# RWKV recurrence in `rw_recur`: how the per-chunk state and intra-chunk products are grouped into matmuls and PSUM banks

A Trainium2 kernel in Tile, reviewed for correctness before it was run.

## The reference

~~~python
import math
import jax, jax.numpy as jnp
from jax import lax
import numpy as np
D_MODEL = 2048
BATCH = 1
SEQ = 256
DEPTH = 1
W_RWKV = D_MODEL // 4
HEAD_DIM_RWKV = 64
N_HEADS_RWKV = W_RWKV // HEAD_DIM_RWKV
LORA_DECAY = 64
LORA_ICLR = 64
LORA_VRES = 32
LORA_GATE = 128
RWKV_GN_EPS = 64e-5
W_GDN = D_MODEL // 4
HEAD_DIM_GDN = 128
N_HEADS_GDN = W_GDN // HEAD_DIM_GDN
CONV_WIDTH = 4
GDN_CHUNK = 64
W_DIFF = D_MODEL // 2
HEAD_DIM_DIFF = 64
N_HEADS_DIFF = W_DIFF // (2 * HEAD_DIM_DIFF)
Q_BLOCK = 128
RWKV_COLS = 3 * W_RWKV + LORA_DECAY + LORA_ICLR + LORA_GATE
GDN_COLS = 4 * W_GDN + 2 * N_HEADS_GDN
DIFF_COLS = 3 * W_DIFF
N_IN = RWKV_COLS + GDN_COLS + DIFF_COLS
MIX_WIDTH = W_RWKV + W_GDN + W_DIFF
FFN_HIDDEN = -(-8 * D_MODEL // (3 * 256)) * 256
NORM_EPS = 1e-6
kernel_name = "hybrid_rwkv7_gdn_diffattn_block"
def rms_norm(x, w, eps=NORM_EPS):
    xf = x.astype(jnp.float32)
    y = xf * lax.rsqrt(jnp.mean(xf * xf, axis=-1, keepdims=True) + eps)
    return (y * w.astype(jnp.float32)).astype(x.dtype)
def l2_normalize(x, eps=NORM_EPS):
    xf = x.astype(jnp.float32)
    return xf * lax.rsqrt(jnp.sum(xf * xf, axis=-1, keepdims=True) + eps)
def token_shift(x):
    return jnp.pad(x, ((0, 0), (1, 0), (0, 0)))[:, :-1]
def causal_depthwise_conv(x, w):
    k, c = w.shape
    return lax.conv_general_dilated(
        x, w[:, None, :].astype(x.dtype), window_strides=(1,), padding=[(k - 1, 0)],
        dimension_numbers=("NWC", "WIO", "NWC"), feature_group_count=c)
def wkv7_scan(r, decay, k, v, a, b):
    bsz, _, h, n = r.shape
    def step(s, inp):
        r_t, w_t, k_t, v_t, a_t, b_t = inp
        sa = jnp.einsum("bhij,bhj->bhi", s, a_t)
        s = s * w_t[:, :, None, :] + sa[..., None] * b_t[:, :, None, :] + v_t[..., None] * k_t[:, :, None, :]
        return s, jnp.einsum("bhij,bhj->bhi", s, r_t)
    xs = tuple(jnp.moveaxis(t, 1, 0) for t in (r, decay, k, v, a, b))
    _, ys = lax.scan(step, jnp.zeros((bsz, h, n, n), jnp.float32), xs)
    return jnp.moveaxis(ys, 0, 1)
def rwkv7_time_mix(p, v_first, w0, w_lora_b, a0, a_lora_b, g_lora_b, k_k, k_a, r_k,
                   ln_w, ln_b, v0, v_lora_b):
    bsz, t, _ = p.shape
    h, n, wd = N_HEADS_RWKV, HEAD_DIM_RWKV, W_RWKV
    r = p[..., 0:wd]
    k = p[..., wd:2 * wd]
    v = p[..., 2 * wd:3 * wd]
    o = 3 * wd
    xw = p[..., o:o + LORA_DECAY]
    o += LORA_DECAY
    xa = p[..., o:o + LORA_ICLR]
    o += LORA_ICLR
    xg = p[..., o:o + LORA_GATE]
    w_log = -jax.nn.softplus(-(w0 + jnp.tanh(xw) @ w_lora_b)) - 0.5
    if v0 is None:
        v_first = v
    else:
        xv = p[..., RWKV_COLS:]
        v = v + (v_first - v) * jax.nn.sigmoid(v0 + xv @ v_lora_b)
    a = jax.nn.sigmoid(a0 + xa @ a_lora_b)
    g = jax.nn.sigmoid(xg) @ g_lora_b
    heads = lambda z: z.reshape(bsz, t, h, n).astype(jnp.float32)
    kk = l2_normalize(heads(k * k_k))
    k = k * (1.0 + (a - 1.0) * k_a)
    rh, kh, vh, ah = heads(r), heads(k), heads(v), heads(a)
    decay = jnp.exp(-jnp.exp(heads(w_log)))
    y = wkv7_scan(rh, decay, kh, vh, -kk, kk * ah)
    mean = jnp.mean(y, axis=-1, keepdims=True)
    var = jnp.mean(jnp.square(y - mean), axis=-1, keepdims=True)
    y = (y - mean) * lax.rsqrt(var + RWKV_GN_EPS)
    y = y * ln_w.reshape(h, n).astype(jnp.float32) + ln_b.reshape(h, n).astype(jnp.float32)
    bonus = jnp.sum(rh * kh * r_k.astype(jnp.float32), axis=-1, keepdims=True) * vh
    out = (y + bonus).reshape(bsz, t, wd).astype(p.dtype) * g
    return out, v_first
def gated_delta_rule_chunked(q, k, v, g, beta):
    bsz, t, h, dk = q.shape
    dv = v.shape[-1]
    c = GDN_CHUNK
    nc = t // c
    ch4 = lambda z: z.reshape(bsz, nc, c, h, z.shape[-1]).transpose(0, 3, 1, 2, 4)
    ch3 = lambda z: z.reshape(bsz, nc, c, h).transpose(0, 3, 1, 2)
    q, k, v = ch4(q * dk ** -0.5), ch4(k), ch4(v)
    g, beta = ch3(g), ch3(beta)
    gc = jnp.cumsum(g, axis=-1)
    idx = jnp.arange(c)
    causal = idx[:, None] >= idx[None, :]
    strict = idx[:, None] > idx[None, :]
    decay = jnp.exp(jnp.where(causal, gc[..., :, None] - gc[..., None, :], -jnp.inf))
    kb = k * beta[..., None]
    m = jnp.where(strict, jnp.einsum("bhnik,bhnjk->bhnij", kb, k) * decay, 0.0)
    lhs = jnp.eye(c, dtype=jnp.float32) + m
    rhs = jnp.concatenate([v * beta[..., None], kb * jnp.exp(gc)[..., None]], axis=-1)
    sol = lax.linalg.triangular_solve(lhs, rhs, left_side=True, lower=True, unit_diagonal=True)
    u, w = sol[..., :dv], sol[..., dv:]
    attn = jnp.einsum("bhnik,bhnjk->bhnij", q, k) * decay
    q_dec = q * jnp.exp(gc)[..., None]
    k_dec = k * jnp.exp(gc[..., -1:] - gc)[..., None]
    g_last = jnp.exp(gc[..., -1])
    def step(s, inp):
        u_c, w_c, q_c, k_c, a_c, gl = inp
        v_new = u_c - jnp.einsum("bhck,bhkv->bhcv", w_c, s)
        o = jnp.einsum("bhck,bhkv->bhcv", q_c, s) + jnp.einsum("bhcj,bhjv->bhcv", a_c, v_new)
        s = s * gl[..., None, None] + jnp.einsum("bhck,bhcv->bhkv", k_c, v_new)
        return s, o
    xs = tuple(jnp.moveaxis(z, 2, 0) for z in (u, w, q_dec, k_dec, attn, g_last))
    _, o = lax.scan(step, jnp.zeros((bsz, h, dk, dv), jnp.float32), xs)
    return o.transpose(1, 0, 3, 2, 4).reshape(bsz, t, h, dv)
def gated_deltanet(p, conv_w, a_log, dt_bias, norm_w):
    bsz, t, _ = p.shape
    h, d, wd = N_HEADS_GDN, HEAD_DIM_GDN, W_GDN
    qkv = jax.nn.silu(causal_depthwise_conv(p[..., :3 * wd], conv_w))
    z = p[..., 3 * wd:4 * wd].reshape(bsz, t, h, d)
    a = p[..., 4 * wd:4 * wd + h].astype(jnp.float32)
    b = p[..., 4 * wd + h:4 * wd + 2 * h].astype(jnp.float32)
    q = l2_normalize(qkv[..., :wd].reshape(bsz, t, h, d))
    k = l2_normalize(qkv[..., wd:2 * wd].reshape(bsz, t, h, d))
    v = qkv[..., 2 * wd:].reshape(bsz, t, h, d).astype(jnp.float32)
    beta = jax.nn.sigmoid(b)
    g = -jnp.exp(a_log.astype(jnp.float32)) * jax.nn.softplus(a + dt_bias.astype(jnp.float32))
    o = gated_delta_rule_chunked(q, k, v, g, beta).astype(p.dtype)
    o = rms_norm(o, norm_w) * jax.nn.silu(z)
    return o.reshape(bsz, t, wd)
def differential_attention(p, q_norm_w, k_norm_w, lq1, lk1, lq2, lk2, subln_w, lambda_init):
    bsz, t, _ = p.shape
    h, d, wd = N_HEADS_DIFF, HEAD_DIM_DIFF, W_DIFF
    q = rms_norm(p[..., :wd].reshape(bsz, t, h, 2, d), q_norm_w)
    k = rms_norm(p[..., wd:2 * wd].reshape(bsz, t, h, 2, d), k_norm_w)
    v = p[..., 2 * wd:3 * wd].reshape(bsz, t, h, 2 * d)
    f32 = jnp.float32
    lam = (jnp.exp(jnp.sum(lq1.astype(f32) * lk1.astype(f32)))
           - jnp.exp(jnp.sum(lq2.astype(f32) * lk2.astype(f32))) + lambda_init)
    scale = d ** -0.5
    outs = []
    for i in range(t // Q_BLOCK):
        s0 = i * Q_BLOCK
        end = s0 + Q_BLOCK
        s = jnp.einsum("bqhmd,bkhmd->bhmqk", q[:, s0:end], k[:, :end]).astype(f32) * scale
        mask = jnp.arange(end)[None, :] <= (s0 + jnp.arange(Q_BLOCK))[:, None]
        prob = jax.nn.softmax(jnp.where(mask, s, -jnp.inf), axis=-1)
        pdiff = prob[:, :, 0] - lam * prob[:, :, 1]
        outs.append(jnp.einsum("bhqk,bkhe->bqhe", pdiff.astype(v.dtype), v[:, :end]))
    o = jnp.concatenate(outs, axis=1)
    o = rms_norm(o, subln_w) * (1.0 - lambda_init)
    return o.reshape(bsz, t, wd)
def setup_inputs(seed: int = 0) -> dict:
    key = jax.random.key(seed)
    ks = iter(jax.random.split(key, 48))
    nrm = lambda shape, scale: scale * jax.random.normal(next(ks), shape, jnp.float32)
    uni = lambda shape, lo, hi: jax.random.uniform(next(ks), shape, jnp.float32, lo, hi)
    L, Lv, D = DEPTH, DEPTH - 1, D_MODEL
    dt = jnp.exp(uni((L, N_HEADS_GDN), math.log(1e-3), math.log(1e-1)))
    return {
        "x": nrm((BATCH, SEQ, D), 1.0),
        "attn_norm_w": 1.0 + nrm((L, D), 0.02),
        "w_in": nrm((L, D, N_IN), D ** -0.5),
        "w_vres_a": nrm((Lv, D, LORA_VRES), D ** -0.5),
        "mu_rwkv": uni((L, RWKV_COLS), 0.0, 1.0),
        "mu_vres": uni((Lv, LORA_VRES), 0.0, 1.0),
        "rwkv_w0": uni((L, W_RWKV), -5.0, 1.0),
        "rwkv_w_lora_b": nrm((L, LORA_DECAY, W_RWKV), 0.5 * LORA_DECAY ** -0.5),
        "rwkv_a0": nrm((L, W_RWKV), 0.5),
        "rwkv_a_lora_b": nrm((L, LORA_ICLR, W_RWKV), 0.5 * LORA_ICLR ** -0.5),
        "rwkv_g_lora_b": nrm((L, LORA_GATE, W_RWKV), LORA_GATE ** -0.5),
        "rwkv_v0": nrm((Lv, W_RWKV), 0.5),
        "rwkv_v_lora_b": nrm((Lv, LORA_VRES, W_RWKV), 0.5 * LORA_VRES ** -0.5),
        "rwkv_k_k": 0.85 + nrm((L, W_RWKV), 0.02),
        "rwkv_k_a": 1.0 + nrm((L, W_RWKV), 0.02),
        "rwkv_r_k": nrm((L, N_HEADS_RWKV, HEAD_DIM_RWKV), 0.1),
        "rwkv_ln_w": 1.0 + nrm((L, W_RWKV), 0.02),
        "rwkv_ln_b": nrm((L, W_RWKV), 0.02),
        "gdn_conv_w": nrm((L, CONV_WIDTH, 3 * W_GDN), CONV_WIDTH ** -0.5),
        "gdn_A_log": jnp.log(uni((L, N_HEADS_GDN), 1.0, 16.0)),
        "gdn_dt_bias": dt + jnp.log(-jnp.expm1(-dt)),
        "gdn_norm_w": 1.0 + nrm((L, HEAD_DIM_GDN), 0.02),
        "diff_q_norm_w": 1.0 + nrm((L, HEAD_DIM_DIFF), 0.02),
        "diff_k_norm_w": 1.0 + nrm((L, HEAD_DIM_DIFF), 0.02),
        "diff_lambda_q1": nrm((L, HEAD_DIM_DIFF), 0.1),
        "diff_lambda_k1": nrm((L, HEAD_DIM_DIFF), 0.1),
        "diff_lambda_q2": nrm((L, HEAD_DIM_DIFF), 0.1),
        "diff_lambda_k2": nrm((L, HEAD_DIM_DIFF), 0.1),
        "diff_subln_w": 1.0 + nrm((L, 2 * HEAD_DIM_DIFF), 0.02),
        "w_out": nrm((L, MIX_WIDTH, D), MIX_WIDTH ** -0.5),
        "ffn_norm_w": 1.0 + nrm((L, D), 0.02),
        "w_ffn_in": nrm((L, D, 2 * FFN_HIDDEN), D ** -0.5),
        "w_ffn_out": nrm((L, FFN_HIDDEN, D), FFN_HIDDEN ** -0.5),
    }
def reference(x, attn_norm_w, w_in, w_vres_a, mu_rwkv, mu_vres, rwkv_w0, rwkv_w_lora_b,
              rwkv_a0, rwkv_a_lora_b, rwkv_g_lora_b, rwkv_v0, rwkv_v_lora_b, rwkv_k_k,
              rwkv_k_a, rwkv_r_k, rwkv_ln_w, rwkv_ln_b, gdn_conv_w, gdn_A_log, gdn_dt_bias,
              gdn_norm_w, diff_q_norm_w, diff_k_norm_w, diff_lambda_q1, diff_lambda_k1,
              diff_lambda_q2, diff_lambda_k2, diff_subln_w, w_out, ffn_norm_w, w_ffn_in,
              w_ffn_out):
    v_first = None
    for l in range(DEPTH):
        h = rms_norm(x, attn_norm_w[l])
        if l == 0:
            w_proj, mu = w_in[l], mu_rwkv[l]
        else:
            w_proj = jnp.concatenate([w_in[l], w_vres_a[l - 1]], axis=1)
            mu = jnp.concatenate([mu_rwkv[l], mu_vres[l - 1]])
        p = h @ w_proj
        p_rw = p[..., :RWKV_COLS] if l == 0 else jnp.concatenate([p[..., :RWKV_COLS], p[..., N_IN:]], axis=-1)
        p_rw = p_rw + (token_shift(p_rw) - p_rw) * mu
        p_gdn = p[..., RWKV_COLS:RWKV_COLS + GDN_COLS]
        p_diff = p[..., RWKV_COLS + GDN_COLS:N_IN]
        if l == 0:
            y_rw, v_first = rwkv7_time_mix(
                p_rw, None, rwkv_w0[l], rwkv_w_lora_b[l], rwkv_a0[l], rwkv_a_lora_b[l],
                rwkv_g_lora_b[l], rwkv_k_k[l], rwkv_k_a[l], rwkv_r_k[l], rwkv_ln_w[l],
                rwkv_ln_b[l], None, None)
        else:
            y_rw, _ = rwkv7_time_mix(
                p_rw, v_first, rwkv_w0[l], rwkv_w_lora_b[l], rwkv_a0[l], rwkv_a_lora_b[l],
                rwkv_g_lora_b[l], rwkv_k_k[l], rwkv_k_a[l], rwkv_r_k[l], rwkv_ln_w[l],
                rwkv_ln_b[l], rwkv_v0[l - 1], rwkv_v_lora_b[l - 1])
        y_gdn = gated_deltanet(p_gdn, gdn_conv_w[l], gdn_A_log[l], gdn_dt_bias[l], gdn_norm_w[l])
        lambda_init = 0.8 - 0.6 * math.exp(-0.3 * l)
        y_diff = differential_attention(
            p_diff, diff_q_norm_w[l], diff_k_norm_w[l], diff_lambda_q1[l], diff_lambda_k1[l],
            diff_lambda_q2[l], diff_lambda_k2[l], diff_subln_w[l], lambda_init)
        mixed = jnp.concatenate([y_rw, y_gdn, y_diff], axis=-1)
        x = x + mixed @ w_out[l]
        h = rms_norm(x, ffn_norm_w[l])
        gate, up = jnp.split(h @ w_ffn_in[l], 2, axis=-1)
        x = x + (jax.nn.silu(gate) * up) @ w_ffn_out[l]
    return x
_first_inputs = setup_inputs
def setup_inputs(seed=0):
    import zlib
    import numpy as np
    out = dict(_first_inputs(seed))
    spreads = {}
    factors = {'rwkv_w_lora_b': 7.939,
     'rwkv_k_k': 8.0,
     'rwkv_k_a': 8.0,
     'rwkv_ln_w': 8.0,
     'rwkv_ln_b': 8.0,
     'gdn_norm_w': 8.0,
     'diff_q_norm_w': 7.195,
     'diff_k_norm_w': 6.194,
     'diff_lambda_q1': 6.286,
     'diff_lambda_k1': 8.0,
     'diff_subln_w': 5.589,
     'ffn_norm_w': 4.371}
    for name, (base, spread) in spreads.items():
        noise = np.random.default_rng([zlib.crc32(name.encode()), seed]).standard_normal(out[name].shape)
        drawn = base * np.exp(spread * noise) if base else spread * noise
        out[name] = __import__('jax').numpy.asarray(drawn.astype(out[name].dtype))
    for name, factor in factors.items():
        out[name] = (out[name] * factor).astype(out[name].dtype)
    return out
_narrow_inputs = setup_inputs
def setup_inputs(seed=0):
    out = dict(_narrow_inputs(seed))
    wider = {'rwkv_k_k': 12.0,
     'rwkv_k_a': 3.65,
     'rwkv_ln_w': 5.2,
     'rwkv_ln_b': 5.35,
     'gdn_norm_w': 4.43,
     'diff_subln_w': 3.35}
    for name, times in wider.items():
        mean = out[name].mean()
        out[name] = (mean + times * (out[name] - mean)).astype(out[name].dtype)
    return out
_drawn_inputs = setup_inputs
def setup_inputs(seed=0):
    import zlib
    import numpy as np
    out = dict(_drawn_inputs(seed))
    spreads = {}
    factors = {}
    for name, (base, spread) in spreads.items():
        noise = np.random.default_rng([zlib.crc32(name.encode()), seed]).standard_normal(out[name].shape)
        drawn = base * np.exp(spread * noise) if base else spread * noise
        out[name] = __import__('jax').numpy.asarray(drawn.astype(out[name].dtype))
    for name, factor in factors.items():
        out[name] = (out[name] * factor).astype(out[name].dtype)
    return out
~~~

## The kernel before

This version passed the check below.

Parts that the change does not touch are left out, as marked.

~~~python
from contextlib import ExitStack
import numpy as np
import concourse.bass as bass
import concourse.tile as tile
from concourse import mybir
F32 = mybir.dt.float32
F32R = mybir.dt.float32r
AF = mybir.ActivationFunctionType
ALU = mybir.AluOpType
AX = mybir.AxisListType
PSUM = bass.MemoryType.PSUM
P = 128
T = 256
D = 2048
KT = D // P
H_RW, N_RW = 8, 64
H_G = 4
H_D = 8
FFN = 5632
NH = FFN // P
COL_RW = 0
COL_G = 1792
COL_D = 3848
EPS = 1e-6
GN_EPS = 64e-5
CDEC = float(np.exp(-0.5))
OSPLIT = 8
TOKB = 4
NORM_AT = 8
AY = 2
WARM = 5
TILES = {"raw": 2, "hi": 4, "lo": 4}
FIRST = 8
GROUPS = (1, 2, 2, 2, 2, 2)
SEVEN = (0, 2, 4, 6)
START = ((0, 1), (1, 1)) + tuple((k, 2) for k in range(2, 16, 2))
SET_NLE = "natural_log_exp_and_others"
SET_SIG = "sigmoid_and_others"
SET_SILU = "silu_and_others"
VCOLS = {}
# ... lines 41 to 50 left out
NV = _vec_layout()
CCOLS = {}
def _constants():
# ... lines 54 to 73 left out
    add("eps", np.tile(np.array([[EPS, GN_EPS, np.log(P ** -0.5)]]), (P, 1)))
    return np.ascontiguousarray(np.concatenate(parts, 1))
CONST = _constants()
EYE32 = np.ascontiguousarray(np.tile(np.eye(32, dtype=np.float32).reshape(1, 32, 32), (64, 1, 1)))
class Queue:
    def __init__(self, tc, eng):
        self.tc, self.eng, self.on, self.last = tc, eng, False, None
    def __getattr__(self, name):
        call = getattr(self.eng, name)
        def queued(*a, **kw):
            r = call(*a, **kw)
            ins = getattr(r, "ins", r)
            if self.on:
                if self.last is not None:
                    self.tc.add_manual_dep(
# ... lines 89 to 94 left out
class Acts:
# ... lines 96 to 98 left out
    def _dep(self, frm, to):
        self.tc.add_manual_dep(
# ... lines 101 to 119 left out
def trunk(tc, A, out, dbg=None):
    nc = tc.nc
    V, S, G, TE = Queue(tc, nc.vector), Queue(tc, nc.scalar), nc.gpsimd, Queue(tc, nc.tensor)
# ... lines 123 to 126 left out
    def pool(name, bufs=1, side="left", space=None):
# ... lines 128 to 130 left out
        cm = tc.tile_pool(name=name, bufs=bufs, **kw)
# ... lines 132 to 142 left out
    def mmbank():
        return mm_pool.tile([P, 512], F32, tag="mm", name=nm("mm"))
    def rwbank():
        return rw_ps.tile([P, 512], F32, tag="rw", name=nm("rw"))
    tog = [0, 0]
    def gdbank(i=None):
# ... lines 149 to 151 left out
        return gd_ps.tile([P, 512], F32, tag=f"gd{i}", name=nm("gd"))
    def anybank():
        tog[0] ^= 1
        return rwbank() if tog[0] else gdbank()
    ident = pc.tile([P, P], F32, name="ident")
    pc.tile([P, 8], F32, name="gap0")
    vec = pc.tile([P, NV], F32, name="vec")
# ... lines 159 to 164 left out
    drv = pc.tile([P, 64], F32, name="drv")
# ... lines 166 to 169 left out
    ones1 = pc.tile([P, P], F32R, name="ones1")
    rst = pc.tile([P, 12], F32, name="rst")
    rs1, lnr1, rsq64, ss2, rs2 = rst[:, 0:2], rst[:, 2:4], rst[:, 4:6], rst[:, 6:8], rst[:, 8:10]
    ssq = pc.tile([P, 8], F32, name="ssq")
# ... lines 174 to 176 left out
    LA = 3
# ... lines 178 to 184 left out
    def fetch_upto(i):
        while state["fetched"] <= min(i, len(units) - 1):
# ... lines 187 to 189 left out
            if u < 2 * len(START):
                raw = p_x.tile([P, 1024], F32, tag="raw", name=nm("raw"), bufs=FIRST + 1)
            else:
                raw = p_raw.tile([P, 1024], F32, tag="raw", name=nm("raw"))
# ... lines 194 to 199 left out
    def stage_upto(i):
        fetch_upto(min(i + FIRST - LA, 2 * len(START) - 1))
        fetch_upto(i)
        while state["next"] <= min(i, len(units) - 1):
# ... lines 204 to 206 left out
            hi = p_hi.tile([P, 1024], F32R, tag="hi", name=nm("hi"))
            lo = p_lo.tile([P, 1024], F32R, tag="lo", name=nm("lo"))
            r, h, l = raws.pop(u), hi[:, :nk * n], lo[:, :nk * n]
            S.copy(h, r)
            V.tensor_tensor(l, r, h.bitcast(F32), op=ALU.subtract)
            staged[u] = (h.rearrange("p (k c) -> p k c", c=n), l.rearrange("p (k c) -> p k c", c=n))
# ... lines 213 to 241 left out
    def advance(gen):
        if gen not in jobs:
            return False
        try:
            next(gen)
            return True
        except StopIteration:
            jobs.remove(gen)
            return False
    def finish(gen):
        while gen in jobs:
# ... lines 253 to 256 left out
    def after(first, then):
        first, then = getattr(first, "ins", first), getattr(then, "ins", then)
        act._dep(then, first)
    def products(banks, ul, i, xs, n=512, parts=False):
        u, k0, nk = ul[i]
        wh, wl = take(u)
# ... lines 263 to 267 left out
        for t, k, p_ in seq:
            seen[t] += 1
            xh, xl = xs(k0 + k)
            state["mm"] = TE.matmul(banks[t][:, 0:n], lhsT=(xl if p_ == 1 else xh)[:, t * P:(t + 1) * P],
                                    rhs=(wl if p_ == 2 else wh)[:, k, :], start=(i == 0 and seen[t] == 1),
                                    stop=(i == len(ul) - 1 and seen[t] == 3 * nk))
    def proj(ul, xs):
        banks = [mmbank(), mmbank()]
# ... lines 276 to 286 left out
    hTh = p_hT.tile([P, KT, T], F32R, name="hTh")
    hTl = p_hT.tile([P, KT, T], F32R, name="hTl")
    cm_l, p_l = pool("lora")
    loras = p_l.tile([P, 2, 512], F32, name="loras")
    lora, glora = loras[:, 0, :], loras[:, 1, :]
    xs1 = p_l.tile([P, T], F32, name="xs1")
    cst = p_l.tile([P, 1152], F32, name="cst")
# ... lines 294 to 299 left out
    V.memset(xs1, 0.0)
    b = rwbank()
    for _ in range(WARM):
        TE.matmul(b[:, 0:T], lhsT=xs1[:, 0:P], rhs=xs1, start=True, stop=True)
    nc.scalar.dma_start(vec, A["vecs"])
    act.window(SET_NLE)
    def load_x():
        xTs = {}
        def fetch_x(q):
            if q < len(START):
                k0, n = START[q]
                xTs[q] = p_x.tile([P, 2, T], F32, tag="xT", name=nm("xT"), bufs=FIRST // 2 + 1)
# ... lines 312 to 315 left out
        for q, (k0, n) in enumerate(START):
            fetch_x(q + FIRST // 2)
            xT = xTs.pop(q)
            xsq = p_x.tile([P, 2, T], F32, tag="xsq", name=nm("xsq"), bufs=2)
# ... lines 320 to 338 left out
    def first_norm():
        b = rwbank()
        for t in range(2):
            after(state["mm"], TE.matmul(b[:, 2 * t:2 * t + 2], lhsT=xs1[:, t * P:(t + 1) * P],
# ... lines 343 to 357 left out
        V.tensor_scalar(negA, negA, -1.0, None, op0=ALU.mult)
        b = rwbank()
        after(state["mm"], TE.matmul(b[:, 0:2], lhsT=C("ones"), rhs=lamt[:, 0:2], start=True, stop=True))
        act(lamt[:, 2:4], b[:, 0:2], AF.Exp)
# ... lines 362 to 377 left out
    sgx = p_l.tile([P, T], F32, tag="xs1", name="sgx")
    bon = prq.tile([P, 4, T], F32, name="bon")
    Yt = prq.tile([P, 2, 512], F32, name="Yt")
    cm_rw, pr = pool("rwp")
    KKR = pr.tile([P, 4, 4, 2, 64], F32, name="KKR")
    AH = pr.tile([P, 4, 2, 4, 128], F32, name="AH")
    KBt = pr.tile([P, 3, 4, 128], F32, name="KBt")
    VU = pr.tile([P, 4, 8, 64], F32, name="VU")
    XT = pr.tile([P, 32, 64], F32, name="XT")
    Pm = pr.tile([P, 32, 32], F32, name="Pm")
# ... lines 388 to 391 left out
    Sbd = pr.tile([P, 4, 128], F32, name="Sbd")
    PC = pr.tile([P, 4, 4], F32, name="PC")
    stmp = pr.tile([P, 4, 64], F32, name="stmp")
    cm_re, pe = pool("rwe", side="right")
    rT = pe.tile([P, 4, T], F32, name="rT")
    kT = pe.tile([P, 4, T], F32, name="kT")
    vT = pe.tile([P, 4, T], F32, name="vT")
    cs = pe.tile([P, 4, T], F32, name="cs")
    Pr = pe.tile([P, 4, 4, 65], F32, name="Pr")
    Pi = pe.tile([P, 4, T], F32, name="Pi")
    aT = pe.tile([P, 4, T], F32, name="aT")
    kk = pe.tile([P, 4, T], F32, name="kk")
    tmp4 = pe.tile([P, 4, T], F32, name="tmp4")
    KB = pe.tile([P, 4, 4, 2, 64], F32, name="KB")
# ... lines 406 to 410 left out
    G.memset(Pr[:, :, :, 0:1], 1.0)
    G.memset(VU[64:128], 0.0)
    G.memset(Sbd, 0.0)
    G.memset(XT[96:128, :, 0:32], 0.0)
    def tokens(banks, n=512):
        res = []
        for t in range(2):
            tk = p_tok.tile([P, 512], F32, tag="tok", name=nm("tok"), bufs=TOKB)
# ... lines 419 to 432 left out
    def v16(t):
        return t.rearrange("p a (c t) -> p (a c) t", t=64)
    KKRv = KKR.rearrange("p a c s t -> p (a c) s t")
    def forward_sub(n, fill, drain, Fa, Fx, Ft, per):
        scr = tc.dram_tile([n, 32, 32], F32, name=nm("scr"))
# ... lines 438 to 454 left out
        yield
    AHf = AH.rearrange("p c a h t -> p (c a h) t")
    def fill_rw(scr):
        for bl in range(2):
# ... lines 459 to 464 left out
    def rw_lora(toks):
        act.window(SET_SIG)
        b = turned(toks, 0, rwbank())
        shift_evac(b, 0, 12, xwa)
        shift_evac(b, 1, 13, xg)
        act(th[0:64], xwa[0:64], AF.Tanh)
        act(sgx, xg, AF.Sigmoid)
        yield
        for m, (rows, rhs, bias, dst) in enumerate(((slice(0, 64), th, "w0", cs), (slice(64, 128), xwa, "a0", aT))):
            for i in range(2):
                b = rwbank()
                for j in range(2):
                    ct = 2 * i + j
                    TE.matmul(b[:, j * T:(j + 1) * T], lhsT=lora[rows, ct * P:(ct + 1) * P], rhs=rhs[rows],
                              start=True, stop=True)
                for j in range(2):
# ... lines 481 to 489 left out
    def rw_k(toks):
        for i in range(2):
            b = turned(toks, i, rwbank())
            for j in range(2):
                ct = 2 * i + j
# ... lines 495 to 497 left out
        for i in range(2):
            b = rwbank()
            k2 = kk[:, 2 * i:2 * i + 2, :].rearrange("p a t -> p (a t)")
            TE.matmul(b, lhsT=C("blk"), rhs=k2, start=True, stop=True)
# ... lines 502 to 518 left out
    def rw_r(toks):
        for i in range(2):
            b = turned(toks, i, rwbank())
            for j in range(2):
                shift_evac(b, j, 2 * i + j, rT[:, 2 * i + j, :])
# ... lines 524 to 527 left out
                                   op0=ALU.mult, op1=ALU.mult)
        yield
        for c in range(4):
            for par in range(2):
                rows = slice(64 * par, 64 * par + 64)
                b = rwbank()
                for hp in range(4):
                    TE.matmul(b[:, hp * P:(hp + 1) * P],
                              lhsT=KB[rows, hp, c, :, :].rearrange("p s t -> p (s t)"),
                              rhs=KKR[rows, hp, c, :, :].rearrange("p s t -> p (s t)"),
                              start=True, stop=True)
                V.tensor_tensor(AH[:, c, par, :, :], b.rearrange("p (a t) -> p a t", t=P),
                                C("maskA").unsqueeze(1).to_broadcast([P, 4, P]), op=ALU.mult)
            yield
        for c in range(3):
            b = rwbank()
            for hp in range(4):
                TE.transpose(b[:, hp * P:(hp + 1) * P], KB[:, hp, c, :, :].rearrange("p s t -> p (s t)"), ident)
            S.copy(KBt[:, c, :, :], b.rearrange("p (a t) -> p a t", t=P))
            if c:
                yield
    def rw_v(toks):
        for i in range(2):
            b = turned(toks, i, rwbank())
            for j in range(2):
                shift_evac(b, j, 8 + 2 * i + j, vT[:, 2 * i + j, :])
            yield
        for i in range(2):
            b = rwbank()
            TE.matmul(b, lhsT=C("blk"), rhs=rT[:, 2 * i:2 * i + 2, :].rearrange("p a t -> p (a t)"),
                      start=True, stop=True)
            V.tensor_tensor(bon[:, 2 * i:2 * i + 2, :], b.rearrange("p (a t) -> p a t", t=T),
                            vT[:, 2 * i:2 * i + 2, :], op=ALU.mult)
        yield
        for c in range(4):
            b = rwbank()
            for hp in range(4):
                TE.transpose(b[0:64, hp * P:(hp + 1) * P], vT[:, hp, c * 64:(c + 1) * 64], ident)
            S.copy(VU[0:64, c, :, :], b[0:64, :].rearrange("p (h v) -> p h v", v=64))
            if c % 2:
                yield
        show("KKR", KKR.rearrange("p a c s t -> p (a c s t)"))
        show("AH", AH.rearrange("p a c s t -> p (a c s t)"))
        show("bon", bon.rearrange("p a t -> p (a t)"))
    def rw_recur():
        V.transpose(X11[64:96, :, :], XT[64:96, :, 0:32])
        yield
        for i in range(2):
            b = rwbank()
            for j in range(16):
                ch = 16 * i + j
                TE.matmul(b[96:128, j * 32:(j + 1) * 32], lhsT=AHf[64:96, ch, 96:128], rhs=X11[64:96, ch, :],
                          start=True, stop=True, tile_position=(64, 96))
            S.copy(Pm[96:128, 16 * i:16 * i + 16, :], b[96:128, :].rearrange("p (c t) -> p c t", t=32))
        yield
        for i in range(2):
            b = rwbank()
            for j in range(16):
                ch = 16 * i + j
                TE.matmul(b[64:96, j * 32:(j + 1) * 32], lhsT=Pm[96:128, ch, :], rhs=XT[96:128, ch, 32:64],
                          start=True, stop=True, tile_position=(96, 64))
            S.copy(XT[64:96, 16 * i:16 * i + 16, 32:64], b[64:96, :].rearrange("p (c t) -> p c t", t=32))
        show("XT", XT.rearrange("p a b -> p (a b)"))
        def hh(par, hp):
            return 2 * hp + par
        def read(c, which, rows):
            b = rwbank()
            for hp in range(4):
                if c > 0:
                    TE.matmul(b[rows, hp * P:(hp + 1) * P], lhsT=KKR[:, hp, c, which, :], rhs=Sbd[:, hp, :],
                              start=(hp == 0), stop=False, skip_group_check=True)
            for h in range(8):
                TE.matmul(b[rows, h * 64:(h + 1) * 64], lhsT=AH[:, c, h % 2, h // 2, 64 * which:64 * which + 64],
                          rhs=VU[:, c, h, :], start=(c == 0 and h == 0), stop=True, skip_group_check=True)
            return b[rows, :]
        up = slice(64, 128)
        for c in range(4):
            yield
            b = read(c, 1, up)
            RH = pr.tile([P, 8, 64], F32, tag="RH", name=nm("RH"), bufs=1)
            S.copy(RH[up], b.rearrange("p (h v) -> p h v", v=64))
            yield
            bU = rwbank()
            for h in range(8):
                TE.matmul(bU[up, h * 64:(h + 1) * 64], lhsT=XT[up, (c * 2 + h % 2) * 4 + h // 2, :],
                          rhs=RH[up, h, :], start=True, stop=True)
            S.copy(VU[up, c, :, :], bU[up, :].rearrange("p (h v) -> p h v", v=64))
            yield
            if c < 3:
                bS = rwbank()
                for h in range(8):
                    hp, par = h // 2, h % 2
                    TE.matmul(bS[64 * par:64 * par + 64, hp * 64:(hp + 1) * 64],
                              lhsT=KBt[:, c, hp, 64 * par:64 * par + 64], rhs=VU[:, c, h, :],
                              start=True, stop=True)
            rows = slice(64 * (c % 2), 64 * (c % 2) + 64)
            S.copy(Yt[rows, c // 2, :], read(c, 0, rows))
            if c < 3:
                src = bS[:, 0:256].rearrange("p (a v) -> p a v", v=64)
                for par in range(2):
                    rows = slice(64 * par, 64 * par + 64)
                    if c > 0:
                        V.tensor_tensor(stmp[rows], src[rows], Sbd[rows, :, 64 * par:64 * par + 64], op=ALU.add)
                    s_ = stmp if c > 0 else src
                    V.tensor_tensor(Sbd[rows, :, 64 * par:64 * par + 64], s_[rows],
                                    PC[rows, :, c].unsqueeze(2).to_broadcast([64, 4, 64]), op=ALU.mult)
    ready = {}
    def await_(key):
        while key not in ready:
            yield
        return ready.pop(key)
    def rw_job():
        yield from rw_k((yield from await_("rk")))
        yield from rw_lora((yield from await_("lora")))
        yield from rw_ka()
        yield from rw_r((yield from await_("rr")))
        fs = spawn(forward_sub(64, fill_rw, drain_rw, Fa, Fx, Ft, 2))
        yield from rw_v((yield from await_("rv")))
        ready["rw_v"] = True
        while fs in jobs:
            yield
        yield from rw_recur()
    ready["rk"] = tokens(banks_k)
    for t in range(2):
        S.activation(ab[:, t, :], banks_lora[t][:, 256:264], AF.Copy, scale=rs1[:, t:t + 1])
    ready["lora"] = tokens(banks_lora, 256)
    ready["rr"] = tokens(proj(plan["rr"], hx))
    ready["rv"] = tokens(proj(plan["rv"], hx))
    banks_z = proj(plan["gz"], hx)
    while "rw_v" not in ready:
        tick()
    close(cm_re)
    cm_g, pg = pool("gdn", side="right")
    qkv = pg.tile([P, 12, T], F32, name="qkv")
    zs = pg.tile([P, 2, 512], F32, name="zs")
    qg, kg, vg = qkv[:, 0:4, :], qkv[:, 4:8, :], qkv[:, 8:12, :]
    act.window(SET_SILU)
    for t in range(2):
        act(zs[:, t, :], banks_z[t], AF.Silu, scale=rs1[:, t:t + 1])
    def conv(toks, ct0):
        for i in range(2):
            yield
            b = turned(toks, i, gdbank())
            for j in range(2):
                ct = ct0 + 2 * i + j
                src = b[:, j * T:(j + 1) * T]
                acc = pg.tile([P, T], F32, tag="cacc", name=nm("cacc"), bufs=2)
                S.activation(acc, src, AF.Copy, scale=vcol("conv", 4 * ct + 3))
                for sft in (1, 2, 3):
                    V.scalar_tensor_tensor(acc[:, sft:T], src[:, 0:T - sft], vcol("conv", 4 * ct + 3 - sft),
                                           acc[:, sft:T], op0=ALU.mult, op1=ALU.add)
                act(qkv[:, ct, :], acc, AF.Silu)
    for i, name in enumerate(("gq", "gk", "gv")):
        cj = spawn(conv(tokens(proj(plan[name], hx)), 4 * i))
    finish(rwj)
    finish(cj)
    close(cm_rw)
    cm_mixrg, p_mixrg = pool("mixrg")
    mixh_a = p_mixrg.tile([P, 8, T], F32R, name="mixh_a")
    mixl_a = p_mixrg.tile([P, 8, T], F32R, name="mixl_a")
    cm_d, pd_ = pool("diff")
    cm_g2, pg2 = pool("gdn2", side="right")
    gns = pg2.tile([P, 2, 16], F32, name="gns")
    vtok = pg2.tile([P, 2, 4, 128], F32, name="vtok")
    NT = pg2.tile([P, 2, 4, 128], F32, name="NT")
    AT = pg2.tile([P, 2, 4, 128], F32, name="AT")
    ET = pg2.tile([P, 2, 4, 128], F32, name="ET")
    XG = pg2.tile([P, 8, 128], F32, name="XG")
    XN = pg2.tile([P, 8, 64], F32, name="XN")
    PG = pg2.tile([P, 8, 64], F32, name="PG")
    kdec = pg2.tile([P, 4, 128], F32, name="kdec")
    egc = pg2.tile([P, 4, 128], F32, name="egc")
    sm = pg2.tile([P, 8, 8], F32, name="sm")
    rso = pg2.tile([P, 2, 4], F32, name="rso")
    S1 = ET[:, 0, :, :]
    RG = ET[:, 1, :, :]
# ... lines 704 to 711 left out
    def rw_post():
        for t in range(2):
            y = Yt[:, t, :].rearrange("p (h v) -> p h v", v=64)
            mean, var = gns[:, t, 0:8], gns[:, t, 8:16]
            V.tensor_reduce(mean, y, axis=AX.X, op=ALU.add)
            V.tensor_scalar(mean, mean, -1.0 / 64.0, None, op0=ALU.mult)
            V.tensor_tensor(y, y, mean.unsqueeze(2).to_broadcast([P, 8, 64]), op=ALU.add)
            sq = p_mixrg.tile([P, 512], F32, tag="sq", name=nm("sq"), bufs=1)
            act(sq, Yt[:, t, :], AF.Square)
            V.tensor_reduce(var, sq.rearrange("p (h v) -> p h v", v=64), axis=AX.X, op=ALU.add)
            rsq(var, var, scale=1.0 / 64.0, bias=gneps_c)
            V.tensor_tensor(y, y, var.unsqueeze(2).to_broadcast([P, 8, 64]), op=ALU.mult)
            yield
        for i in range(2):
            yield
            b = turned([Yt[:, t, :] for t in range(2)], i, rwbank())
            y2 = p_mixrg.tile([P, 512], F32, tag="y2", name=nm("y2"), bufs=1)
            for j in range(2):
# ... lines 730 to 732 left out
            V.tensor_tensor(y2, y2, bon[:, 2 * i:2 * i + 2, :].rearrange("p a t -> p (a t)"), op=ALU.add)
            b = rwbank()
            for j in range(2):
                ct = 2 * i + j
# ... lines 737 to 740 left out
            ml = mixl_a[:, 2 * i:2 * i + 2, :].rearrange("p a t -> p (a t)")
            S.copy(mh, y2)
            V.tensor_tensor(ml, y2, mh.bitcast(F32), op=ALU.subtract)
    def gdn_front():
# ... lines 745 to 754 left out
        def squares(i):
            sq = pg2.tile([P, 512], F32, tag="gsq", name=nm("gsq"), bufs=2)
            sqh = pg2.tile([P, 512], F32R, tag="gsqh", name=nm("gsqh"), bufs=1)
            sql = pg2.tile([P, 512], F32R, tag="gsql", name=nm("gsql"), bufs=1)
            act(sq, qkv[:, 2 * i:2 * i + 2, :].rearrange("p a t -> p (a t)"), AF.Square)
            S.copy(sqh, sq)
            V.tensor_tensor(sql, sq, sqh.bitcast(F32), op=ALU.subtract)
            return sq, sqh, sql
        def l2(i, sqs):
            sq, sqh, sql = sqs
            x2 = qkv[:, 2 * i:2 * i + 2, :].rearrange("p a t -> p (a t)")
            b = gdbank()
            TE.matmul(b, lhsT=ones1, rhs=sqh, start=True, stop=False)
            TE.matmul(b, lhsT=ones1, rhs=sql, start=False, stop=True)
            rsq(sq, b, b2=lnsc_c if i < 2 else None)
            V.tensor_tensor(x2, x2, sq, op=ALU.mult)
        sq = squares(2)
        yield
        b = gdbank()
        TE.matmul(b[:, 0:8], lhsT=C("triu"), rhs=ggf, start=True, stop=True)
        V.tensor_copy(gcf, b[:, 0:8])
# ... lines 776 to 780 left out
        for c in range(2):
            yield
            b = gdbank()
            for h in range(4):
                TE.matmul(b[:, h * P:(h + 1) * P], lhsT=gg[:, c, h:h + 1].to_broadcast([P, P]), rhs=C("triu"),
# ... lines 786 to 800 left out
        for c in range(2):
            yield
            cs_ = slice(c * P, (c + 1) * P)
            b = gdbank()
            for h in range(4):
                TE.matmul(b[:, h * P:(h + 1) * P], lhsT=kg[:, h, cs_], rhs=kg[:, h, cs_], start=True, stop=True)
# ... lines 807 to 810 left out
        def fill_g(scr):
            for bl in range(4):
                r = slice(32 * bl, 32 * bl + 32)
                nc.scalar.dma_start(scr[8 * bl:8 * bl + 8].rearrange("c s t -> s c t"), NTf[r, :, r])
        def drain_g(scr2):
            for bl in range(4):
                r = slice(32 * bl, 32 * bl + 32)
                nc.scalar.dma_start(XG[r, :, r], scr2[8 * bl:8 * bl + 8].rearrange("c s t -> s c t"))
        v32 = lambda t: t.rearrange("p a t -> p (a t)").rearrange("p (a b) -> p a b", b=32)
        fs = forward_sub(32, fill_g, drain_g, v32(qkv[0:32, 0:4, :]), v32(qkv[0:32, 8:12, :]),
                         ET[0:32].rearrange("p c h t -> p (c h t)"), 2)
        for c in range(2):
            cs_ = slice(c * P, (c + 1) * P)
            b = gdbank()
            for h in range(4):
                TE.matmul(b[:, h * P:(h + 1) * P], lhsT=kg[:, h, cs_], rhs=qg[:, h, cs_], start=True, stop=True)
            V.tensor_tensor(AT[:, c, :, :], b.rearrange("p (h t) -> p h t", t=P), ET[:, c, :, :], op=ALU.mult)
            b = gdbank()
            for h in range(4):
                TE.transpose(b[:, h * P:(h + 1) * P], vg[:, h, cs_], ident)
            S.copy(vtok[:, c, :, :], b.rearrange("p (h t) -> p h t", t=P))
            yield
        b = gdbank()
        for h in range(4):
            TE.transpose(b[:, h * P:(h + 1) * P], kg[:, h, 0:P], ident)
# ... lines 836 to 841 left out
    def gdn_final():
# ... lines 843 to 847 left out
        for r in (0, 64):
            b = gdbank()
            for ch in range(8):
                TE.matmul(b[r + 32:r + 64, ch * 32:(ch + 1) * 32], lhsT=NTf[r:r + 32, ch, r + 32:r + 64],
                          rhs=XN[r:r + 32, ch, 0:32], start=True, stop=True, tile_position=(r, r + 32))
            S.copy(PG[r + 32:r + 64, :, 0:32], b[r + 32:r + 64, 0:256].rearrange("p (c t) -> p c t", t=32))
        yield
        b = gdbank()
        for ch in range(8):
            TE.matmul(b[32:64, ch * 32:(ch + 1) * 32], lhsT=XG[32:64, ch, 32:64], rhs=PG[32:64, ch, 0:32],
                      start=True, stop=True, tile_position=(32, 32))
        S.copy(XN[32:64, :, 0:32], b[32:64, 0:256].rearrange("p (c t) -> p c t", t=32))
        for r in (0, 64):
            b = gdbank()
            for ch in range(8):
                TE.matmul(b[r:r + 32, ch * 32:(ch + 1) * 32], lhsT=PG[r + 32:r + 64, ch, 0:32],
                          rhs=XG[r + 32:r + 64, ch, r + 32:r + 64], start=True, stop=True,
                          tile_position=(r + 32, r))
            S.copy(XG[r:r + 32, :, r + 32:r + 64], b[r:r + 32, 0:256].rearrange("p (c t) -> p c t", t=32))
        yield
        b = gdbank()
        for ch in range(8):
            TE.matmul(b[64:128, ch * 64:(ch + 1) * 64], lhsT=NTf[0:64, ch, 64:128], rhs=XN[0:64, ch, :],
                      start=True, stop=True)
        S.copy(PG[64:128], b[64:128, :].rearrange("p (c t) -> p c t", t=64))
        yield
        b = gdbank()
        for ch in range(8):
            TE.matmul(b[0:64, ch * 64:(ch + 1) * 64], lhsT=PG[64:128, ch, :], rhs=XG[64:128, ch, 64:128],
                      start=True, stop=True)
        S.copy(XG[0:64, :, 64:128], b[0:64, :].rearrange("p (c t) -> p c t", t=64))
        show("XG", XG.rearrange("p a b -> p (a b)"))
        yield
        for c in range(2):
            if c == 0:
                rg = vtok[:, 0, :, :]
            else:
                b = gdbank()
                for h in range(4):
                    TE.matmul(b[:, h * P:(h + 1) * P], lhsT=kg[:, h, P:T], rhs=S1[:, h, :], start=True, stop=True)
# ... lines 888 to 891 left out
                yield
            b = gdbank()
            for h in range(4):
                TE.matmul(b[:, h * P:(h + 1) * P], lhsT=XG[:, 4 * c + h, :], rhs=rg[:, h, :], start=True, stop=True)
# ... lines 896 to 898 left out
            if c == 0:
                b = gdbank()
                for h in range(4):
                    TE.matmul(b[:, h * P:(h + 1) * P], lhsT=kdec[:, h, :], rhs=vn[0][:, h, :], start=True, stop=True)
                S.copy(S1, b.rearrange("p (h t) -> p h t", t=P))
            b = gdbank()
            for h in range(4):
                o = b[:, h * P:(h + 1) * P]
                TE.matmul(o, lhsT=AT[:, c, h, :], rhs=vn[c][:, h, :], start=True, stop=(c == 0))
                if c == 1:
                    TE.matmul(o, lhsT=egc[:, h, :], rhs=S1[:, h, :], start=False, stop=True)
            sq = pg2.tile([P, 512], F32, tag="gsq", name=nm("gsq"), bufs=2)
            act(sq, b, AF.Square)
# ... lines 912 to 914 left out
            for h in range(4):
                hs = slice(h * P, (h + 1) * P)
                V.scalar_tensor_tensor(sq[:, hs], b[:, hs], ro[:, h:h + 1], zs[:, c, hs], op0=ALU.mult, op1=ALU.mult)
            show(f"gd{c}", sq)
            yield
            yield
            b = gdbank()
            for h in range(4):
                TE.transpose(b[:, h * P:(h + 1) * P], sq[:, h * P:(h + 1) * P], ident)
# ... lines 924 to 928 left out
    def diff_evac(j, banks, res):
        qns = []
        for t in range(2):
# ... lines 932 to 935 left out
            qn = p_tok.tile([P, 512], F32, tag="tok", name=nm("qn"), bufs=TOKB)
# ... lines 937 to 954 left out
    def attention(g, qT, kT_, v_):
        for i in range(2):
            nk = 1 if i == 0 else 2
            W = nk * P
            mask = C("maskD")[:, P:2 * P] if i == 0 else C("maskD")
            s = [pdr.tile([P, 4, T], F32, tag=f"s{m}", name=nm("s"), bufs=1) for m in range(2)]
            st = pdr.tile([P, 2, 4, 4], F32, tag="st", name=nm("st"), bufs=2)
            mx, z = st[:, 0, :, :], st[:, 1, :, :]
            per = 4 if i == 0 else 2
            for h0_ in range(0, 4, per):
                bk = [rwbank(), gdbank()]
                for hx_ in range(per):
                    for m in range(2):
                        r = slice(64 * m, 64 * m + 64)
                        h = h0_ + hx_
                        TE.matmul(bk[m][:, hx_ * W:(hx_ + 1) * W], lhsT=qT[r, h, i * P:(i + 1) * P],
# ... lines 971 to 993 left out
            for k in range(nk):
# ... lines 995 to 997 left out
                pt = pdr.tile([P, 4, P], F32, tag=f"pt{k}", name=nm("pt"), bufs=1)
                S.copy(pt, b.rearrange("p (h t) -> p h t", t=P))
                pts.append(pt)
            yield
# ... lines 1002 to 1006 left out
            on = pdr.tile([P, 4, P], F32, tag="on", name=nm("on"), bufs=1)
# ... lines 1008 to 1032 left out
    R = {}
    def side_job():
# ... lines 1035 to 1043 left out
        x2 = [p_x2.tile([P, D], F32, name=f"xr{t}") for t in range(2)]
        p_x2.tile([P, 40], F32, name="gap")
        R["dr"], pdr = pool("diffr", side="right")
        mixh_d = pdr.tile([P, 8, T], F32R, name="mixh_d")
        mixl_d = pdr.tile([P, 8, T], F32R, name="mixl_d")
# ... lines 1049 to 1056 left out
    for g in range(2):
        ops = []
        for j in range(3):
            banks = proj(plan["d", g, j], hx)
            if j == 2:
                res = pd_.tile([P, 2, 512], F32, tag="dv", name=nm("dv"), bufs=2)
            else:
                res = pd_.tile([P, 4, T], F32, tag=f"dqk{j}", name=nm("dqk"), bufs=2)
# ... lines 1065 to 1089 left out
    def ext(n):
        x4 = prq.tile([P, 4, T], F32, tag="bon", name=nm("xa"))
        s4 = prq.tile([P, 2, 4, P], F32, tag="Yt", name=nm("xs"))
# ... lines 1093 to 1111 left out
        for s_, h_, l_ in ss:
            S.copy(h_, s_)
            V.tensor_tensor(l_, s_, h_.bitcast(F32), op=ALU.subtract)
            yield
# ... lines 1116 to 1119 left out
    def old(tag, shape):
        return pd_.tile(shape, F32R, tag=tag, name=nm("sums"), bufs=2)
    def small():
        return p_tok.tile([P, 512], F32, tag="tok", name=nm("sm"), bufs=TOKB)
# ... lines 1124 to 1127 left out
    for key in ("oA", "oB"):
# ... lines 1129 to 1133 left out
        for n in range(4):
            banks = proj(plan[key, n], mixs)
            for t in range(2):
                o = x2[t][:, 512 * n:512 * (n + 1)]
                V.tensor_tensor(o, o, banks[t], op=ALU.add)
                if key == "oB":
                    junk = p_tok.tile([P, 512], F32, tag="tok", name=nm("junk"), bufs=TOKB)
# ... lines 1141 to 1181 left out
    for n in range(4):
        seq.append(("out", gi, n, plan_out(n, 4 * (c0 - ng), 4 * ng)))
    first = {"raw": [(p_l, "loras", 1), (p_l, "cst", 1)], "hi": [], "lo": [(prq, "bon", 1), (prq, "Yt", 1)]}
    homes = {}
    for kind, old_ in (("raw", p_raw), ("hi", p_hi), ("lo", p_lo)):
# ... lines 1187 to 1189 left out
    def buf(kind):
        home, tag, n = homes[kind][turn[kind] % len(homes[kind])]
        turn[kind] += 1
        return home.tile([P, 1024], F32 if kind == "raw" else F32R, tag=tag, name=nm(kind), bufs=n)
# ... lines 1194 to 1197 left out
    def load():
        while at["load"] < min(len(queue), at["limit"]) and at["raw"] + len(queue[at["load"]][1]) <= 4 + TILES["raw"]:
            tiles = []
            for two in queue[at["load"]][1]:
# ... lines 1202 to 1208 left out
    def take_f(u):
        while at["stage"] < len(queue) and (at["stage"] <= u or
                                            at["cooked"] + need(at["stage"]) - at["used"] <= 4 + TILES["hi"]):
            stage_one()
        at["used"] += need(u)
        return ready_w.pop(u)
    def split(r, n=1024):
        h, l = buf("hi"), buf("lo")
        S.copy(h[:, 0:n], r[:, 0:n])
        return h, l, lambda: V.tensor_tensor(l[:, 0:n], r[:, 0:n], h[:, 0:n].bitcast(F32), op=ALU.subtract)
    def half(hl, j):
# ... lines 1220 to 1257 left out
    def triple(bank, a, w, start, stop):
        for n, (x, y) in enumerate(((a[0], w[0]), (a[0], w[1]), (a[1], w[0]))):
            TE.matmul(bank, lhsT=x, rhs=y, start=start and n == 0, stop=stop and n == 2)
    def tok_half(k, t):
        return hTh[:, k, t * P:(t + 1) * P], hTl[:, k, t * P:(t + 1) * P]
    def hid_cols(ab_, hid, c, late):
# ... lines 1264 to 1268 left out
        for i in range(2):
            yield
            b = gdbank(1)
            turned([x for x, _ in ab_], i, b)
            h_, l_ = [t[:, 4 * c + 2 * i:4 * c + 2 * i + 2, :].rearrange("p a t -> p (a t)") for t in hid]
            S.copy(h_, b)
            V.tensor_tensor(l_, b, h_.bitcast(F32), op=ALU.subtract)
    def first_pair(ul):
# ... lines 1277 to 1297 left out
    def pair(ul):
        p2, p3, p5, p4 = mmbank(), mmbank(), mmbank(), mmbank()
        p1, p6 = rwbank(), rwbank()
        p7 = gdbank(0)
        s_units = [q for _, q in ul if q in SEVEN]
        for i, (u, q) in enumerate(ul):
# ... lines 1304 to 1317 left out
            else:
                e = [k for k in range(KT // 2) if k not in SEVEN].index(q)
                for bank, a, col in ((p2, 0, 0), (p3, 2, 1), (p5, 1, 1), (p4, 1, 0)):
                    for j, k in enumerate((k0, k1)):
                        x = (dif_h[:, e, j, :], dif_l[:, e, j, :]) if a == 2 else tok_half(k, a)
                        triple(bank, x, w[2 * j + col], first and j == 0, last and j == 1)
            tick()
            if q == s_units[-1]:
                c11 = small()
                u2 = small()
                u3 = small()
                S.copy(c11, p1)
                V.tensor_tensor(u2, c11, p6, op=ALU.add)
                V.tensor_tensor(u3, u2, p7, op=ALU.add)
# ... lines 1332 to 1341 left out
    for what, gi, j, ul in seq:
        if what == "in":
            if j == 0:
                hids.append([(p_mixrg, pf)[gi % 2].tile([P, 8, T], F32R, tag=tag, name=nm(tag), bufs=1)
# ... lines 1346 to 1351 left out
        else:
            hh_, hl_ = hids[gi]
            banks = [mmbank(), mmbank()]
            for i, (u, k0) in enumerate(ul):
                w = take_f(u)
                for t in range(2):
                    for jj in range(2):
                        a = [h[:, k0 + jj, t * P:(t + 1) * P] for h in (hh_, hl_)]
                        triple(banks[t], a, w[jj], i == 0 and jj == 0, i == len(ul) - 1 and jj == 1)
                tick()
            for t in range(2):
# ... lines 1363 to 1368 left out
def _lay(inputs):
# ... lines 1370 to 1374 left out
    parts = {
# ... lines 1376 to 1381 left out
        "qn": np.tile(f["diff_q_norm_w"][0], 2).reshape(P, 1),
        "kn": np.tile(f["diff_k_norm_w"][0], 2).reshape(P, 1),
# ... lines 1384 to 1386 left out
        "alog": np.tile(f["gdn_A_log"][0].reshape(1, 4), (P, 1)),
        "dtb": np.tile(f["gdn_dt_bias"][0].reshape(1, 4), (P, 1)),
# ... lines 1389 to 1396 left out
def kernel(**inputs):
    import concourse.bacc as _bacc
    from concourse.bass_utils import run_bass_kernel_spmd as _run
    nc = _bacc.Bacc("TRN2", target_bir_lowering=False, num_devices=1)
    arrays, aps = {}, {}
    for name, a in _lay(inputs).items():
        a = np.ascontiguousarray(a)
        arrays[f"in_{name}"] = a
        aps[name] = nc.dram_tensor(f"in_{name}", a.shape, mybir.dt.from_np(a.dtype), kind="ExternalInput").ap()
    out = nc.dram_tensor("out_0", (T, D), F32, kind="ExternalOutput").ap()
# ... lines 1407 to 1411 left out
~~~

## The change

The old loop ran `read` twice per chunk, once for the right-hand side `RH` and once for the output rows of `Yt`, each with 64 output columns of the array in use. The new `read(c)` computes both halves at once into one 128-partition bank: rows 0:64 hold the output part and rows 64:128 the right-hand side, using only the V rows of `VU`. Once U is known, `read_rest` adds the U contribution to rows 0:64 of the same bank and copies them to `Yt`. The bank now stays live across the chunk, so `bU` moves to the other PSUM pool through `gdbank()`.

~~~diff
--- before.py
+++ after.py
@@ -589,26 +589,32 @@
             S.copy(XT[64:96, 16 * i:16 * i + 16, 32:64], b[64:96, :].rearrange("p (c t) -> p c t", t=32))
         show("XT", XT.rearrange("p a b -> p (a b)"))
         def hh(par, hp):
             return 2 * hp + par
-        def read(c, which, rows):
+        def read(c):
             b = rwbank()
             for hp in range(4):
                 if c > 0:
-                    TE.matmul(b[rows, hp * P:(hp + 1) * P], lhsT=KKR[:, hp, c, which, :], rhs=Sbd[:, hp, :],
-                              start=(hp == 0), stop=False, skip_group_check=True)
+                    TE.matmul(b[:, hp * P:(hp + 1) * P], lhsT=KKR[:, hp, c, :, :].rearrange("p s t -> p (s t)"),
+                              rhs=Sbd[:, hp, :], start=(hp == 0), stop=False, skip_group_check=True)
             for h in range(8):
-                TE.matmul(b[rows, h * 64:(h + 1) * 64], lhsT=AH[:, c, h % 2, h // 2, 64 * which:64 * which + 64],
-                          rhs=VU[:, c, h, :], start=(c == 0 and h == 0), stop=True, skip_group_check=True)
-            return b[rows, :]
+                TE.matmul(b[:, h * 64:(h + 1) * 64], lhsT=AH[0:64, c, h % 2, h // 2, :], rhs=VU[0:64, c, h, :],
+                          start=(c == 0 and h == 0), stop=False, skip_group_check=True)
+            return b
+        def read_rest(b, c):
+            for h in range(8):
+                TE.matmul(b[0:64, h * 64:(h + 1) * 64], lhsT=AH[up, c, h % 2, h // 2, 0:64], rhs=VU[up, c, h, :],
+                          start=False, stop=True, skip_group_check=True)
+            rows = slice(64 * (c % 2), 64 * (c % 2) + 64)
+            S.copy(Yt[rows, c // 2, :], b[0:64, :])
         up = slice(64, 128)
         for c in range(4):
             yield
-            b = read(c, 1, up)
+            b = read(c)
             RH = pr.tile([P, 8, 64], F32, tag="RH", name=nm("RH"), bufs=1)
-            S.copy(RH[up], b.rearrange("p (h v) -> p h v", v=64))
-            yield
-            bU = rwbank()
+            S.copy(RH[up], b[up, :].rearrange("p (h v) -> p h v", v=64))
+            yield
+            bU = gdbank()
             for h in range(8):
                 TE.matmul(bU[up, h * 64:(h + 1) * 64], lhsT=XT[up, (c * 2 + h % 2) * 4 + h // 2, :],
                           rhs=RH[up, h, :], start=True, stop=True)
             S.copy(VU[up, c, :, :], bU[up, :].rearrange("p (h v) -> p h v", v=64))
@@ -619,10 +625,9 @@
                     hp, par = h // 2, h % 2
                     TE.matmul(bS[64 * par:64 * par + 64, hp * 64:(hp + 1) * 64],
                               lhsT=KBt[:, c, hp, 64 * par:64 * par + 64], rhs=VU[:, c, h, :],
                               start=True, stop=True)
-            rows = slice(64 * (c % 2), 64 * (c % 2) + 64)
-            S.copy(Yt[rows, c // 2, :], read(c, 0, rows))
+            read_rest(b, c)
             if c < 3:
                 src = bS[:, 0:256].rearrange("p (a v) -> p a v", v=64)
                 for par in range(2):
                     rows = slice(64 * par, 64 * par + 64)
~~~

## The check

The check is the build for the chip, then a run in the instruction-level simulator with its race detector on. The run must end, and the outputs must be finite and agree with the reference within bounds. The ways it can end:

A. it passes
B. a data race: two accesses to the same memory (SBUF, PSUM or DRAM) that nothing orders, a PSUM bank conflict among them
C. a semaphore race: a wait that different increments can meet, or an increment or clear that is not ordered with a wait and can change what the wait sees
D. deadlock or hang: instructions wait on each other for ever, whether the build finds the cycle, the simulator stops, or the run times out
E. NaN or inf turns up in an output or on the way
F. wrong values: finite, but they differ from the reference by more than the check allows
G. a read of memory that was never written or still holds another tile's data, or an access out of bounds
H. the build refuses the kernel: no space, an operand or instruction that the hardware rules do not allow, or a check of the builder such as low-precision accumulation
I. the chip stops the program with an error

## The review, before the run

**Algebra.** The old `which=1` read contracted all 128 rows of `AH` with `VU`, but `VU[64:128]` was still zero from `G.memset(VU[64:128], 0.0)` for that chunk. Dropping K rows 64:128 therefore changes nothing there. The old `which=0` read ran after U was copied. The new one takes V rows in `read` and U rows in `read_rest`, which gives the same sum. The `Sbd` used is the one before this chunk's update in both versions. `KKR[:, hp, c, :, :]` flattened as `(s t)` puts s=0 in output rows 0:64 and s=1 in rows 64:128, and the columns of `AH` have the same order. Output column `hp*128 + par*64 + v` equals `h*64 + v`, so the two matmul families line up.

**PSUM written-bits.** For c>0 the `hp == 0` matmul has `start=True` and M=128, so it clears the whole bank in all four quadrants. The other three find clear bits and overwrite; 4 × 128 = 512 columns are covered. The eight `AH` matmuls then accumulate. For c=0 only h=0 starts, and h=1..7 overwrite; 8 × 64 = 512 columns. `read_rest` with `start=False` finds bits set in rows 0:64 and adds. Nothing else writes that bank in between, since the tile owns it.

**Mid-group read.** `S.copy(RH[up], b[up, :]...)` reads rows 64:128 when their last matmul had `stop=False`, and no later matmul closes those rows. The Trainium skill's PSUM page says `last_mm` has no observable effect and that a synchronised read of a partial sum is allowed. Every matmul on `b` carries `skip_group_check=True`. What remains open is whether the simulator keeps group state despite that flag. This is the least trusted place.

**Bank slots.** `pair` uses four `mm`, two `rw` and `gdbank(0)`, while `hid_cols` uses `gdbank(1)`. That adds up to 8 banks, so `rw` has two slots. Per chunk `b` and `bS` are live together: two. A third `rw` tile for `bU` would not fit well, and `bU = gdbank()` avoids it. The old `b` is freed by the `Yt` copy, which depends only on earlier code. During `rw_recur` the other jobs are `conv`, which uses `gdbank`, and `proj`, which uses `mmbank`. No visible job takes an `rw` tile across these yields. `conv` does not hold its bank over a yield. All dependencies point backwards in code order, so pinned queues cannot cycle. Four extra `gdbank()` calls would keep an alternating toggle's parity.

**Ordering on `b`.** The chain is `read` matmuls, `RH` copy, `bU` matmuls, `VU[up]` copy, `read_rest`, `Yt` copy. Each link is a tracked tile dependency. ScalarE's read of `b[up]` therefore finishes before TensorE writes `b[0:64]`. The row tile changes from 0 to 64 on the same bank and quadrants, which could collide if concurrent, but this same chain separates the two.

**Operand legality.** K=64 with M=128 appears already in `lora[rows, ...]`. Lhs rows 64:128 with output rows 0:64 appears already in `gdn_final` (`lhsT=PG[64:128, ch, :]` into `b[0:64, ...]`). For odd c, `S.copy(Yt[rows, c // 2, :], b[0:64, :])` moves partitions 0:64 to 64:128. The visible evacuation copies keep matching lanes, so this is new, but each operand has its own start address and both starts are quadrant-aligned. Shapes are 64 × 512 on both sides.

**Names.** `up` is assigned before `read_rest` is first called, and the outer `b` is not rebound between `read` and `read_rest`.

**Uninitialised reads.** `RH` is written and read only at `[up]`. `VU[0:64]` is filled in `rw_v`.

**Numerics.** The same fp32 products are summed in a slightly different grouping.

A 82%, B 3%, C 1%, D 3%, E 1%, F 3%, G 2%, H 4%, I 1%.

Forecast: A.

## The result

The version passed the check. It also gave the right result on a Trainium2 chip.

## Why

The outcome shown is a simulator pass with the race detector on and a right result on a Trainium2 chip. No run leaves a part out, so the reasons below come from the code.

**Accumulation bits.** One bank `b` now collects up to three sets of matmuls. For c > 0 only the `hp == 0` matmul of the `KKR` set has `start=True`. Its output is `b[:, ...]`, all 128 partitions, so it clears the written-bits of the whole bank in all four quadrants.

The other three state matmuls overwrite, the eight `AH` matmuls add, and `read_rest` adds with `start=False`. For c = 0 the single start is at `h == 0`, also over 128 partitions, and the other seven overwrite their own 64 columns.

Two slips would have given finite wrong values (not run). A `start=True` at h = 0 in `read_rest` would clear the bits of rows 0:64, so the U products would replace the state and V products. A start at h = 0 of the `AH` set for every c would do the same to the state term.

**The read in mid-group.** `S.copy(RH[up], b[up, :]...)` reads rows 64:128, whose last matmul carried `stop=False`. The Trainium skill's PSUM page says that a synchronised read of a partial sum is allowed and that the last-matmul flag has no observable effect. All matmuls on `b` carry `skip_group_check=True`, and the build and the simulator accepted the read.

**Order on the bank.** `read_rest` reads `VU[up, c, ...]`. That is written by the copy from `bU`, whose matmuls read `RH`, which is copied from `b[up, :]`. ScalarE has therefore left the bank before TensorE writes rows 0:64 again.

The same chain separates the matmuls on array rows 0:64 from those on rows 64:128. Row tiles that write one bank and quadrant at once can collide, and this chain keeps them apart.

**Slots.** `pair` holds two `rwbank()` tiles at once, so the tag has at least two slots. In code order the loop now takes `b`, then `bS`, then the next `b`. The next `b` stands after the `Yt` copy that frees the last one, and the next `bS` stands after the `Sbd` updates that read the last one. Every waiter follows its holder.

`bU = gdbank()` keeps that alternation. With `rwbank()` the order would be `b`, `bU`, `bS`. If there were just two slots, handed out strictly in turn, `bS` would wait for `b`, which `read_rest` releases only later in code order. If any free slot serves, `bS` could take the slot of `bU` after the `VU` copy, for which it waits anyway. Neither was run.

**Values.** `read` takes rows 0:64 of `AH` and `VU`, and `read_rest` takes rows 64:128. Together they give the old 128-row product. For the right-hand side the old read met zeros in `VU[64:128]`, from `G.memset(VU[64:128], 0.0)`, so nothing is lost. The state product uses `Sbd` before this trip's update, as before.

**Moving partitions.** For c = 1 and c = 3, `S.copy(Yt[rows, c // 2, :], b[0:64, :])` reads partitions 0:64 and writes 64:128. Earlier the matmul's own output rows did this placing. Both results depend on this move and came out right.

**Not settled.** The pool sizes and parts of the body of `gdbank` and of the queue's dependency code are left out above, so the slot argument rests partly on inference. No timing is shown. The count of matmuls in the reads, without those of `bU` and `bS`, falls from 24 to 20 for each chunk with c > 0 and stays at 16 for c = 0, but whether the kernel became faster is not shown.

## On a chip

A simulator pass alone leaves open whether silicon keeps the partial sums right when ScalarE reads a bank in mid-group and matmuls from another row tile then add to it. The Trainium skill's PSUM page allows the synchronised read and reports collisions only for accesses that overlap in time, and the chip run shown above gave the right result.

## The review in hindsight

The forecast was right. What decided it was the chain "`read` matmuls, `RH` copy, `bU` matmuls, `VU[up]` copy, `read_rest`, `Yt` copy", together with the count of starts per bank. The first spoke against a race or a bank collision on `b`, and the second, with the algebra, spoke against wrong values.

The place it trusted least, the read of rows whose last matmul had `stop=False`, was a fair choice, since the code shows only the flag `skip_group_check=True` and not what the simulator does with it. The run closed that point. The partition move for odd c was also found and rightly judged legal.

One step was left loose. "A third `rw` tile for `bU` would not fit well" was not worked out. With two slots the answer depends on whether they are handed out in turn or from a free pool: in turn, `bS` would wait for a bank released only later in code order; from a free pool, it could follow `bU`. The forecast did not rest on it, because the changed loop takes only `b` and `bS` from that tag.

## What to carry to other kernels

When two PSUM results are merged into one bank that stays open across other work, count the starts per bank and quadrant: it is enough to have one start in each, on the first matmul issued there, that covers every partition to be used there, and none on the part added later. Then find the data chain that puts the mid-group reader between the first and the second set of writes. Finally list the tiles of that tag in code order, because a longer-lived bank changes who must release before whom, and moving a short-lived tile to another pool can keep the order simple.
